# A change to a kernel

A Trainium2 kernel in raw Bass. Each change is traced through the code before it is run; then its result is given, and at the end why.

## The inputs

From the reference program:

~~~python
D_MODEL = 1024
BATCH = 1
SEQ = 1024
DEPTH = 1
DEC_BATCH = 8
DEC_SEQ = 1
PAST_LEN = 8192
PAGE_SIZE = 128
N_META = 16
RET_HEADS = 4
RET_HEAD_DIM = 128
RET_W = RET_HEADS * RET_HEAD_DIM
CONV_CH = D_MODEL - RET_W
CONV_WIDTH = 31
CHUNK = 128
ROPE_BASE = 10000.0
D_FF = ((8 * D_MODEL // 3 + 255) // 256) * 256
IN_COLS = 4 * RET_W + 2 * CONV_CH
EPS = 1e-6
kernel_name = "hymba_retnet_conformer_decode_step"
_drawn_inputs = setup_inputs
def setup_inputs(seed: int = 0) -> dict:
    key = jax.random.key(seed)
    ks = jax.random.split(key, 20)
    f32 = jnp.float32
    nrm = lambda k, shape, s: jax.random.normal(k, shape, f32) * s
    gain = lambda k: 1.0 + nrm(k, (DEPTH, D_MODEL), 0.05)
    return {
        "x_prompt": nrm(ks[0], (BATCH, SEQ, D_MODEL), 1.0),
        "x_sample": nrm(ks[1], (DEC_BATCH, DEC_SEQ, D_MODEL), 1.0),
        "state_ret": nrm(ks[2], (DEPTH, DEC_BATCH, RET_HEADS, RET_HEAD_DIM, RET_HEAD_DIM), 0.1),
        "state_conv": nrm(ks[3], (DEPTH, DEC_BATCH, CONV_WIDTH - 1, CONV_CH), 0.5),
        "meta_tokens": nrm(ks[4], (N_META, D_MODEL), 1.0),
        "norm_mix_pre": gain(ks[5]),
        "norm_mix_post": gain(ks[6]),
        "norm_ffn_pre": gain(ks[7]),
        "norm_ffn_post": gain(ks[8]),
        "w_in": nrm(ks[9], (DEPTH, D_MODEL, IN_COLS), D_MODEL ** -0.5),
        "conv_w": nrm(ks[10], (DEPTH, CONV_WIDTH, CONV_CH), CONV_WIDTH ** -0.5),
        "conv_b": nrm(ks[11], (DEPTH, CONV_CH), 0.02),
        "conv_ln_g": 1.0 + nrm(ks[12], (DEPTH, CONV_CH), 0.05),
        "conv_ln_b": nrm(ks[13], (DEPTH, CONV_CH), 0.02),
        "w_out": nrm(ks[14], (DEPTH, RET_W + CONV_CH, D_MODEL), (RET_W + CONV_CH) ** -0.5),
        "w_ffn_in": nrm(ks[15], (DEPTH, D_MODEL, 2 * D_FF), D_MODEL ** -0.5),
        "w_ffn_out": nrm(ks[16], (DEPTH, D_FF, D_MODEL), D_FF ** -0.5),
    }
def setup_inputs(seed=0):
    import zlib
    import numpy as np
    out = dict(_drawn_inputs(seed))
    spreads = {}
    factors = {'conv_ln_b': 4.899}
    for name, (base, spread) in spreads.items():
        noise = np.random.default_rng([zlib.crc32(name.encode()), seed]).standard_normal(out[name].shape)
        drawn = base * np.exp(spread * noise) if base else spread * noise
        out[name] = __import__('jax').numpy.asarray(drawn.astype(out[name].dtype))
    for name, factor in factors.items():
        out[name] = (out[name] * factor).astype(out[name].dtype)
    return out
~~~

## The kernel

This version passes the check below. Parts that the changes do not touch are left out, as marked.

~~~python
from contextlib import ExitStack
import concourse.bass as bass
from concourse import mybir
ALU = mybir.AluOpType
ACT = mybir.ActivationFunctionType
AX_X = mybir.AxisListType.X
F32 = mybir.dt.float32
F32R = mybir.dt.float32r
P = 128
D = 1024
SEQ = 1024
META = 16
NS = 8
H = 4
DH = 128
RW = H * DH
CC = D - RW
CT = CC // P
CW = 31
DFF = 2816
KT = D // P
EPS = 1e-6
PAST = 8192
ROPE_BASE = 10000.0
T_IN = META + SEQ + NS
T_OUT = SEQ + NS
TILES = SEQ // P
# ... lines 28 to 30 left out
UPAD = CW - 1
UCOLS = UPAD + T_IN
NG = DFF // (2 * P)
SLOTS = 4
FRAW = 3
# ... lines 36 to 44 stand in the diff
N_TAB = 140
def gammas():
    return [1.0 - 2.0 ** (-5.0 - h) for h in range(H)]
def build(nc, x_prompt, x_sample, state_ret, state_conv, meta, n_mix_pre, n_mix_post, n_ffn_pre,
# ... lines 49 to 52 left out
    with ctx:
        def at(name, shape, off, dt=F32):
            return nc.alloc_sbuf_tensor_at(name, shape, dt, offset=off)
        def sem(name):
            return ctx.enter_context(nc.semaphore(name))
# ... lines 58 to 60 left out
        C = B + 2 * half_in
        CTAIL = C + SLOTS * 4096 + SLOTS * 8192
        DD = C + SLOTS * 4096 + FSLOTS * 8192
# ... lines 64 to 88 left out
        state_sb = at("state_sb", [P, H, NS, DH], C)
# ... lines 90 to 93 left out
        fx_hi = at("fx_hi", [P, 2, D], CTAIL, F32R)
        fx_lo = at("fx_lo", [P, 2, D], CTAIL + 8192, F32R)
        mask = at("mask", [P, H, P], CTAIL)
        R = at("R", [P, 2, H, DH], CTAIL + 2048)
        ST = at("ST", [P, 2, H, P], CTAIL + 6144)
        sqj = at("sqj", [P, H, DH], CTAIL + 10240)
        kcol = at("kcol", [P, H, NS], CTAIL + 12288)
        v_s = at("v_s", [NS, H, DH], CTAIL + 14336)
        gain_pre = at("gain_pre", [P, D], CTAIL + 2048)
# ... lines 103 to 108 stand in the diff
        h_sc = at("h_sc", [P, 3, D], A)
        sq3 = at("sq3", [P, D], C + FRAW * 4096)
        u = at("u", [P, CT, UCOLS], DD)
        cacc = at("cacc", [P, 2, SEQ], DD + CT * UCOLS * 4)
        yn = at("yn", [P, 2, CC], DD + CT * UCOLS * 4)
        sg = at("sg", [P, 2, OC], DD + 5 * 4096)
        small = DD + CT * UCOLS * 4 + 2 * SEQ * 4
        t_sm = at("t_sm", [P, N_TAB], small)
        cw = at("cw", [P, CT, CW + 3], small + 608)
        ys = at("ys", [P, CT, NS], small + 1152)
        ysc = at("ysc", [P, CT, NS], small + 1280)
        st = at("st", [P, 160], small + 1408)
        nhalf = at("nhalf", [P, H], small + 2048)
        osT = at("osT", [P, H, NS], small + 2080)
        ost = at("ost", [H * NS, DH], small + 2208)
        h = [at(f"h{t}", [P, D], DD + 4096 * t if t < 5 else h_late + 4096 * (t - 5)) for t in range(9)]
        ident = t_sm[:, 0:P]
        last_u = R[0:CW - 1, 1].rearrange("p a n -> p (a n)")
        new_u = sqj[0:NS, :, :].rearrange("p a n -> p (a n)")
        ps = ctx.enter_context(nc.psum_tensor("ps", [P, 8, 512], F32))
        ps2 = ps[:, :, :].rearrange("p (a b) n -> p a (b n)", b=2)
        s_tab, s_x, s_misc, s_gpre = sem("tables_in"), [sem(f"x_in{t}") for t in range(9)], sem("misc_in"), sem("gain_pre_in")
        s_nh, s_upad = sem("neg_half_set"), sem("u_pad_zeroed")
        s_ss, s_var, s_rstd, s_xs, s_xT, s_xhi, s_xlo = (sem(n) for n in (
            "x_sumsq", "x_var", "x_rstd", "x_scaled", "x_transposed", "xn_hi_done", "xn_lo_done"))
        s_cwT, s_cw, s_scT, s_sp, s_sr, s_ysc = (sem(n) for n in (
            "convw_transposed", "convw_copied", "sconv_transposed", "sprod_done", "sprod_reduced", "ysc_done"))
        raw_in = [sem(f"raw_in{r}") for r in range(SLOTS)]
        s_whi, s_wlo = sem("w_hi_done"), sem("w_lo_done")
        s_job = sem("in_job_done")
# ... lines 139 to 145 stand in the diff
        s_vTt, s_S, s_vtok, s_ktok, s_st, s_O, s_kv, s_R, s_sq, s_red, s_ovar, s_orstd, s_on, s_oT, s_ret, s_rhi, s_rlo = (
            sem(n) for n in ("v_transposed", "scores_done", "v_tok_done", "k_tok_done", "scores_masked", "o_done",
                             "kv_done", "R_done", "o_squared", "o_sumsq", "o_var", "o_rstd", "o_normed",
                             "oT_done", "ret_out", "ret_hi", "ret_lo"))
        s_kcol, s_sgam, s_vb, s_vbd = (sem(n) for n in (
            "k_sample_scaled", "state_decayed", "v_sample_spread", "state_updated"))
        s_rp, s_cpout, s_csout = sem("ret_prompt_out"), sem("conv_prompt_out"), sem("conv_sample_out")
        s_yT, s_bn, s_bna, s_lvar, s_lrstd, s_nm, s_yn, s_ynT, s_cs, s_chi, s_clo = (sem(n) for n in (
            "y_transposed", "bn_stats_done", "bn_aggr_done", "ln_var", "ln_rstd", "ln_shift", "y_normed",
            "yn_transposed", "conv_out", "conv_hi", "conv_lo"))
        s_state = [sem(f"state_in{i}") for i in range(H)]
        s_rsout, s_os, s_osc, s_osT, s_ossq, s_osvar, s_osr, s_osn, s_osb, s_osg, s_oshi, s_oslo = (
            sem(n) for n in ("ret_sample_out", "os_done", "os_copied",
                             "os_transposed", "os_sumsq", "os_var", "os_rstd", "os_normed", "os_back", "os_gated",
                             "os_hi", "os_lo"))
        s_wojob, s_wo = sem("out_job_done"), sem("out_evacuated")
        s_gains = sem("gains_in")
        s_h_in = [sem(f"h_in{t}") for t in range(9)]
        s_mT, s_mss, s_mvar, s_mr, s_mg, s_h, s_hss, s_hvar, s_hr, s_hs, s_hT, s_fhi, s_flo = (sem(n) for n in (
            "mix_transposed", "mix_sumsq", "mix_var", "mix_rstd", "mix_scaled", "h_done", "h_sumsq", "h_var",
            "h_rstd", "h_scaled", "h_transposed", "xf_hi_done", "xf_lo_done"))
        fraw_in = [sem(f"ffn_raw_in{r}") for r in range(FRAW)]
        f_whi, f_wlo = sem("ffn_w_hi"), sem("ffn_w_lo")
        s_gate, s_up, s_silu, s_prod, s_ahi, s_alo, s_down, s_acc, s_accz = (sem(n) for n in (
            "gate_done", "up_done", "silu_done", "act_product", "act_hi_done", "act_lo_done", "down_done",
            "acc_added", "acc_zeroed"))
        s_glast, s_fT, s_fss, s_fvar, s_fr, s_fsc, s_y = (sem(n) for n in (
            "gain_last_in", "ffn_transposed", "ffn_sumsq", "ffn_var", "ffn_rstd", "ffn_scaled", "y_done"))
        s_yout = sem("y_out")
# ... lines 175 to 179 left out
            nc.tensor.matmul(out, hi, mhi, start=first, stop=False)
            nc.tensor.matmul(out, lo, mhi, start=False, stop=False)
            return nc.tensor.matmul(out, hi, mlo, start=False, stop=last)
# ... lines 183 to 194 stand in the diff
        def _(sp):
            sp.dma_start(t_sm[:, :], tab[:, :]).then_inc(s_tab, 16)
# ... lines 197 to 203 left out
            def load_ab(un):
                c0 = 4 * RW + un % 2 * CC + un // 2 * P
                load_unit(un % SLOTS, w_in_v[:, :, c0:c0 + P], un + 1)
            for un in range(SLOTS):
                load_ab(un)
            sp.dma_start(cwrows[0:CW, :], conv_w[0]).then_inc(s_misc, 16)
            sp.dma_start(cwrows[CW:CW + 1, :], conv_b[0:1, :]).then_inc(s_misc, 16)
            sp.dma_start(cwrows[CW + 1:CW + 2, :], ln_g[0:1, :]).then_inc(s_misc, 16)
            sp.dma_start(cwrows[CW + 2:CW + 3, :], ln_b[0:1, :]).then_inc(s_misc, 16)
# ... lines 213 to 215 left out
            sp.dma_start(conv_sample[0, :, 0:CW - 2, :], state_conv[0, :, 1:CW - 1, :]).then_inc(s_csout, 16)
# ... lines 217 to 249 left out
            with sp.Fori(0, NG) as g:
                for r in range(FSLOTS):
                    sp.wait_ge(f_wlo, FSLOTS * g + r + 1)
                    if r < 4:
                        src = w_gu_v[:, :, bass.ds(g * (2 * P) + (r // 2) * P + (r % 2) * DFF, P)]
                        dst = f_raw[:, r % FRAW, :].rearrange("p (k n) -> p k n", k=KT)
                    else:
                        src = w_ffn_out[0, bass.ds(g * (2 * P) + (r - 4) * P, P), :]
                        dst = f_raw[:, r % FRAW, :]
                    sp.dma_start(dst, src).then_inc(fraw_in[r % FRAW], 16)
            sp.wait_ge(s_up, 6 * NG)
            sp.dma_start(g_last[:, :], n_ffn_post[0:1, :].to_broadcast([P, D])).then_inc(s_glast, 16)
            for t in range(9):
                c0, n = OUT_TILES[t]
                sp.wait_ge(s_y, t + 1)
                dst = y_prompt[0, c0:c0 + n, :] if t < TILES else y_sample[:, 0, :]
                sp.dma_start(dst, o_last[0:n, t, :]).then_inc(s_yout, 16)
# ... lines 267 to 271 left out
        def _(pool):
            g = nc.gpsimd
            def power(dst, src, wait, count, done):
                pool.wait_ge(wait, count)
                g.tensor_tensor(dst, src, nhalf[0:src.shape[0], 0:src.shape[1]], ALU.pow).then_inc(done, 1)
            pool.sem_inc(s_alo, 2)
            g.memset(nhalf[:, :], -0.5).then_inc(s_nh, 1)
            g.memset(u[:, :, 0:UPAD], 0.0).then_inc(s_upad, 1)
            pool.wait_ge(s_nh, 1)
# ... lines 281 to 286 stand in the diff
                c0, n = IN_CHUNKS[c]
                dst = (qT if un < H else kT)[:, un % H, c0:c0 + n]
                sw = swp[:, j % 2, 0:n]
                pool.wait_ge(s_sw, 2 * (j + 1))
                g.tensor_tensor(sw, sw, rope[:, 1, c0:c0 + n], ALU.mult).then_inc(s_sws, 1)
# ... lines 292 to 297 stand in the diff
                power(st[0:m, q + 1:q + 2], st[0:m, q:q + 1], s_lvar, n + 1, s_lrstd)
            def conv_hi(n):
                c0, m = OUT_TILES[n]
                pool.wait_ge(s_cs, CT * (n + 1))
# ... lines 302 to 328 stand in the diff
            def h_power(t):
                n = OUT_TILES[t][1]
                power(st[0:n, 141 + t:142 + t], st[0:n, 132 + t:133 + t], s_hvar, t + 1, s_hr)
            for step in range(9 + 3):
                t = step - 1
                if 0 <= t < 9:
# ... lines 335 to 337 left out
                    g.tensor_tensor(h[t][0:n, :], h[t][0:n, :], tmp3[0:n, t % 2, :], ALU.add).then_inc(s_h, 1)
# ... lines 339 to 362 left out
        def _(act):
# ... lines 364 to 372 left out
            def x_square(t):
# ... lines 374 to 377 left out
                s.activation(junk0[0:n, :], x_st[0:n, t, :], ACT.Square,
                             accum_out=st[0:n, t:t + 1]).then_inc(s_ss, 1)
            def x_hi(t):
                act.wait_ge(s_xT, t + 1)
                src = ps2[:, t % 4, :].rearrange("p (k n) -> p k n", k=KT)
                if t == 0:
                    s.copy(xn_hi[:, :, 0:META], src[:, :, 0:META])
                    s.copy(xn_hi[:, :, META + SEQ:T_IN], src[:, :, META:META + NS]).then_inc(s_xhi, 1)
                else:
                    c0 = META + (t - 1) * P
                    s.copy(xn_hi[:, :, c0:c0 + P], src).then_inc(s_xhi, 1)
            def w_split_hi(n):
                act.wait_ge(raw_in[n % SLOTS], 16 * (n // SLOTS + 1))
                m = n - SLOTS
                if 0 <= m < N_IN - SLOTS:
                    act.wait_ge(s_job, 3 * (m + 1))
                if N_IN - SLOTS <= m < N_IN:
                    act.wait_ge(s_job, 3 * N_IN - SLOTS + m - (N_IN - SLOTS) + 1)
                elif m >= N_IN:
                    act.wait_ge(s_wojob, 3 * (m - N_IN + 1))
                s.copy(w_hi[:, n % SLOTS, :], raw[:, n % SLOTS, :]).then_inc(s_whi, 1)
# ... lines 399 to 403 left out
                x_hi(t)
            act.wait_ge(s_cwT, 1)
# ... lines 406 to 411 stand in the diff
                if un < 8:
                    kind, r = un % 2, un // 2
                for c, (c0, n) in enumerate(IN_CHUNKS):
                    j = 3 * un + c
                    jg = 3 * r + c
                    act.wait_ge(s_job, j + 1)
                    src = ps[:, in_bank(un, c), 0:n]
                    if kind == 0:
                        s.copy(u[:, r, UPAD + c0:UPAD + c0 + n], src).then_inc(s_ab, 1)
                    elif kind == 1:
                        if jg >= 2:
                            act.wait_ge(s_glu, jg - 1)
                        s.activation(swp[:, jg % 2, 0:n], src, ACT.Sigmoid).then_inc(s_ab, 1)
                    elif kind <= 3:
                        jj = j - 24
                        act.wait_ge(s_glu, 12)
                        if jj >= 2:
                            act.wait_ge(s_rot, jj - 1)
                        s.copy(swp[0:64, j % 2, 0:n], src[64:128]).then_inc(s_sw, 1)
# ... lines 431 to 436 stand in the diff
                c0, n = IN_CHUNKS[j // H]
                act.wait_ge(s_job, 3 * (N_IN - SLOTS) + j + 1)
# ... lines 439 to 444 stand in the diff
            s.copy(v_s[:, :, :], ps[0:NS, 2, :].rearrange("p (a n) -> p a n", a=H)).then_inc(s_vs, 1)
            s.copy(ST[0:META, 0], ps[0:META, 0, :].rearrange("p (a n) -> p a n", a=H)).then_inc(s_vm, 1)
            def v_tok(n):
                c0 = META + n * P
                act.wait_ge(s_vTt, n + 1)
                s.copy(vT[:, :, c0:c0 + P], ps[:, 0, :].rearrange("p (a n) -> p a n", a=H)).then_inc(s_vtok, 1)
            def ret_hi(i):
                a, b = RET_SPLITS[i]
                act.wait_ge(s_ret, b)
                s.copy(mix_hi[:, 0:H, a * P:b * P], gT[:, :, META + a * P:META + b * P]).then_inc(s_rhi, 1)
            def y_norm(n):
                m = P if n < TILES else NS
                q = 80 + 3 * (n % 2)
# ... lines 458 to 463 stand in the diff
                m = P if n < TILES else NS
                c0 = META + n * P
# ... lines 466 to 487 stand in the diff
                if n >= 1:
# ... lines 489 to 519 stand in the diff
                act.wait_ge(fraw_in[r % FRAW], 16 * (r // FRAW + 1))
                act.wait_ge(s_wojob, 3 * (N_OUT - SLOTS + r + 1))
                s.copy(w_hi[:, r, :], f_raw[:, r % FRAW, :]).then_inc(f_whi, 1)
            for m in range(N_OUT):
                for c, (c0, w) in enumerate(OUT_CHUNKS):
                    act.wait_ge(s_wojob, 3 * m + c + 1)
                    s.copy(mixT[:, m, c0:c0 + w], ps[:, in_bank(m, c), 0:w]).then_inc(s_wo, 1)
                if m + SLOTS < N_OUT:
                    w_split_hi(N_IN + SLOTS + m)
# ... lines 529 to 534 left out
            def mix_sum(t):
# ... lines 536 to 541 left out
                s.activation(sq3[0:n, :], ps2[0:n, t % 2, :], ACT.Square,
                             accum_out=st[0:n, 96 + t:97 + t]).then_inc(s_mss, 1)
            def h_sum(t):
# ... lines 545 to 551 left out
                s.activation(sq3[0:n, :], h[t][0:n, :], ACT.Square,
                             accum_out=st[0:n, 123 + t:124 + t]).then_inc(s_hss, 1)
# ... lines 554 to 566 left out
            def ffn_hi(slot, raw_slot, count):
                act.wait_ge(fraw_in[raw_slot], count)
                dst = w_hi[:, slot, :] if slot < SLOTS else fx_hi[:, slot - SLOTS, :]
# ... lines 570 to 590 left out
            for t in range(9):
                c0, n = OUT_TILES[t]
                act.wait_ge(s_fT, t + 1)
                s.activation(ps2[0:n, 2 + t % 2, :], ps2[0:n, t % 2, :], ACT.Square,
                             accum_out=st[0:n, 86 + 3 * (t % 2):87 + 3 * (t % 2)]).then_inc(s_fss, 1)
        @block.vector
        def _(dve):
# ... lines 598 to 608 left out
            def x_scale(t):
# ... lines 610 to 613 left out
                v.scalar_tensor_tensor(out=xs_st[0:n, t % 3, :], in0=x_st[0:n, t, :],
                                       scalar=st[0:n, 20 + t:21 + t], in1=gain_pre[0:n, :],
                                       op0=ALU.mult, op1=ALU.mult).then_inc(s_xs, 1)
            def x_lo(t):
                dve.wait_ge(s_xhi, t + 1)
                src = ps2[:, t % 4, :].rearrange("p (k n) -> p k n", k=KT)
                if t == 0:
                    v.tensor_tensor(xn_lo[:, :, 0:META], src[:, :, 0:META],
                                    xn_hi[:, :, 0:META].bitcast(F32), ALU.subtract)
                    v.tensor_tensor(xn_lo[:, :, META + SEQ:T_IN], src[:, :, META:META + NS],
                                    xn_hi[:, :, META + SEQ:T_IN].bitcast(F32), ALU.subtract).then_inc(s_xlo, 1)
# ... lines 625 to 628 left out
            def w_split_lo(n):
                dve.wait_ge(s_whi, n + 1)
# ... lines 631 to 648 stand in the diff
            for t in range(9):
                if t + 1 < 9:
# ... lines 651 to 657 left out
            for ct in range(CT):
                for j in range(2):
                    src = ps[:, 6 + ct // 2, (ct % 2) * 240 + j * 120:(ct % 2) * 240 + (j + 1) * 120]
                    v.tensor_tensor(sprod[:, ct, 4 * j:4 * j + 4, :], src.rearrange("p (b w) -> p b w", b=4),
                                    cw[:, ct, 0:CW - 1].unsqueeze(1).to_broadcast([P, 4, CW - 1]),
                                    ALU.mult).then_inc(s_sp, 1)
            dve.wait_ge(s_sp, 8)
            v.tensor_reduce(ysc[:, :, :], sprod[:, :, :, :], AX_X, ALU.add).then_inc(s_sr, 1)
            dve.wait_ge(s_sr, 1)
            v.tensor_tensor(ysc[:, :, :], ysc[:, :, :],
                            cw[:, :, CW:CW + 1].to_broadcast([P, CT, NS]), ALU.add).then_inc(s_ysc, 1)
            for n in range(LEADS):
                w_split_lo(n)
            tap = 0
            for un in range(N_IN - SLOTS):
# ... lines 673 to 676 left out
                for c, (c0, n) in enumerate(IN_CHUNKS):
                    j = 3 * un + c
                    jg = 3 * r + c
                    if kind == 1:
# ... lines 681 to 684 left out
                        v.tensor_tensor(uu, uu, swp[:, jg % 2, 0:n], ALU.mult).then_inc(s_glu, 1)
                    elif kind in (2, 3):
# ... lines 687 to 692 left out
                        v.tensor_tensor(rc[:, jj % 2, 0:n], ps[:, in_bank(un, c), 0:n],
                                        rope[:, 0, c0:c0 + n], ALU.mult).then_inc(s_t1, 1)
                    if un == 7 and c == 2:
                        dve.wait_ge(s_glu, 12)
                        dve.wait_ge(s_ysc, 1)
                        for ct in range(CT):
# ... lines 699 to 711 stand in the diff
            v.tensor_tensor(ST[0:META, 1], ps[0:META, 1, :].rearrange("p (a n) -> p a n", a=H),
                            t_sm[0:META, C_DECMETA:C_DECMETA + H].unsqueeze(2).to_broadcast([META, H, DH]),
                            ALU.mult).then_inc(s_km, 1)
            def state_update(b):
                dve.wait_ge(s_vb, b + 1)
                dve.wait_ge(s_sgam, H)
                dve.wait_ge(s_kcol, 1)
                for hh in range(H):
                    sv = state_sb[:, hh, b, :]
                    ins = v.scalar_tensor_tensor(out=sv, in0=ps[:, 7, hh * DH:(hh + 1) * DH],
                                                 scalar=kcol[:, hh, b:b + 1], in1=sv, op0=ALU.mult, op1=ALU.add)
                ins.then_inc(s_vbd, 1)
            def mask_scores(n):
# ... lines 725 to 729 left out
                v.tensor_tensor(ST[:, n % 2], ps[:, 2, :].rearrange("p (a n) -> p a n", a=H),
                                mask[:, :, :], ALU.mult).then_inc(s_st, 1)
# ... lines 732 to 742 left out
            def ret_lo(i):
                a, b = RET_SPLITS[i]
                dve.wait_ge(s_rhi, i + 1)
                v.tensor_tensor(mix_lo[:, 0:H, a * P:b * P], gT[:, :, META + a * P:META + b * P],
                                mix_hi[:, 0:H, a * P:b * P].bitcast(F32), ALU.subtract).then_inc(s_rlo, 1)
            def ln_stats(n):
                m = P if n < TILES else NS
                dve.wait_ge(s_yT, n + 1)
                v.bn_stats(st[0:m, 72:78], ps[0:m, y_bank(n), :]).then_inc(s_bn, 1)
                dve.wait_ge(s_bn, n + 1)
                v.bn_aggr(st[0:m, 78:80], st[0:m, 72:78]).then_inc(s_bna, 1)
                dve.wait_ge(s_bna, n + 1)
                q = 80 + 3 * (n % 2)
                if n >= 2:
                    dve.wait_ge(s_yn, n - 1)
                v.tensor_scalar(st[0:m, q:q + 1], st[0:m, 79:80], 1.0, EPS, ALU.mult, ALU.add).then_inc(s_lvar, 1)
            def ln_shift(n):
                m = P if n < TILES else NS
                q = 80 + 3 * (n % 2)
                dve.wait_ge(s_lrstd, n + 1)
                v.tensor_scalar(st[0:m, q + 2:q + 3], st[0:m, 78:79], st[0:m, q + 1:q + 2], -1.0,
                                ALU.mult, ALU.mult).then_inc(s_nm, 1)
            def conv_lo(n):
                dve.wait_ge(s_chi, n + 1)
                c0, m = OUT_TILES[n]
                src = u[:, :, META + c0:META + c0 + P] if n < TILES else ys[:, :, :]
                v.tensor_tensor(mix_lo[:, H:KT, c0:c0 + m], src, mix_hi[:, H:KT, c0:c0 + m].bitcast(F32),
                                ALU.subtract).then_inc(s_clo, 1)
            dve.wait_ge(s_kv, 1)
            v.tensor_copy(R[:, 0], ps[:, 4, :].rearrange("p (a n) -> p a n", a=H)).then_inc(s_R, 1)
            mask_scores(0)
            k_tok(0)
            gam = gammas()
            for n in range(TILES):
# ... lines 777 to 788 stand in the diff
                    dve.wait_ge(s_cpout, 16)
                for hh in range(H):
                    ins = v.scalar_tensor_tensor(out=R[:, (n + 1) % 2, hh, :], in0=R[:, n % 2, hh, :],
# ... lines 792 to 842 stand in the diff
                            ALU.subtract).then_inc(s_oslo, 1)
            def f_split_lo(slot, raw_slot, count):
# ... lines 845 to 848 left out
            for n in range(N_IN + SLOTS, N_IN + N_OUT):
                w_split_lo(n)
# ... lines 851 to 853 left out
            def mix_var(t):
                n = OUT_TILES[t][1]
                dve.wait_ge(s_mss, t + 1)
                v.tensor_scalar(st[0:n, 105 + t:106 + t], st[0:n, 96 + t:97 + t], 1.0 / D, EPS,
                                ALU.mult, ALU.add).then_inc(s_mvar, 1)
# ... lines 859 to 934 left out
        def _(pe):
            mm = nc.tensor.matmul
            tr = pe.transpose
# ... lines 938 to 1005 left out
            def load_chunk(n):
# ... lines 1007 to 1019 left out
                else:
                    pe.wait_ge(s_ret, n - 2)
                for hh in range(H):
                    tr(ps[:, 1, hh * DH:(hh + 1) * DH], kT[:, hh, c], ident)
                if n >= 1:
                    pe.wait_ge(s_st, n)
                for hh in range(H):
                    ins = mm(ps[:, 2, hh * P:(hh + 1) * P], kT[:, hh, c], qT[:, hh, c],
                             start=True, stop=True)
                ins.then_inc(s_S, 1)
            def o_back(n):
                c = slice(META + n * P, META + (n + 1) * P)
                pe.wait_ge(s_on, n + 1)
                pe.wait_ge(s_ktok, min(n + 3, TILES))
                if n >= 1:
                    pe.wait_ge(s_ret, n)
                for hh in range(H):
# ... lines 1037 to 1061 stand in the diff
                ins.then_inc(s_yT, 1)
# ... lines 1063 to 1082 stand in the diff
                                 qT[:, hh, META + SEQ + b:META + SEQ + b + 1], start=True, stop=True)
                ins.then_inc(s_os, 1)
            pe.wait_ge(s_km, 1)
            pe.wait_ge(s_vm, 1)
            pe.wait_ge(s_smc, 2)
            kv(ST[:, 1], ST[:, 0], META)
# ... lines 1089 to 1106 stand in the diff
                if n == 0:
                    pe.wait_ge(s_smc, 2)
                if n >= 2:
                    pe.wait_ge(s_on, n - 1)
                for hh in range(H):
                    out = ps[:, o_bank(n), hh * DH:(hh + 1) * DH]
                    mm(out, ST[:, n % 2, hh, :], vT[:, hh, c], start=True, stop=False)
                    ins = mm(out, qT[:, hh, c], R[:, n % 2, hh, :], start=False, stop=True)
# ... lines 1115 to 1140 stand in the diff
                pe.wait_ge(s_rlo, sum(a < min(last, TILES) for a, _ in RET_SPLITS))
                if c == 0:
                    pe.wait_ge(s_R, TILES + 1)
                    pe.wait_ge(s_cs, CT * TILES)
                if c == 2:
                    pe.wait_ge(s_oslo, 1)
                    pe.wait_ge(s_cs, CT * (TILES + 1))
            project(6, 8, None, s_wo, OUT_CHUNKS, mix_hi, mix_lo, s_wojob, mix_ready)
            pe.wait_ge(s_wo, CREDIT_AB + 3 * N_OUT)
            def mix_back(t):
                c0, n = OUT_TILES[t]
                if t >= 2:
                    pe.wait_ge(s_mg, t - 1)
                for k in range(KT):
                    ins = tr(ps2[0:n, t % 2, k * P:(k + 1) * P], mixT[:, k, c0:c0 + n], ident)
# ... lines 1156 to 1205 left out
def tables():
# ... lines 1207 to 1210 left out
    scale = float(DH) ** -0.5
# ... lines 1212 to 1246 left out
~~~

## The check

Each version is built for the chip and then run in the instruction-level simulator with its race detector on. The run must end, and the outputs must be finite and agree with the reference within bounds. A version can fail by a data race, a semaphore race, a deadlock, NaN or inf, wrong values, a read of memory that it has not written, or a refusal by the build. The simulator fills memory that was never written with NaN and refuses most reads of bytes that still belong to an earlier tile. The race detector takes semaphore waits and drains, with what follows from them, as order. Queue order serves between TensorE's matmuls and transposes, except in the row-tile case below; on another engine it does not order a compute instruction's write after an earlier compute instruction's read, whatever the distance. It also counts as data races, when nothing orders them, two engines on one PSUM bank and 32-partition quadrant, reads included; two matmuls from different row tiles of one tiling mode into one bank and quadrant; and two Pool instructions in which different Q7 cores both read or both write the same 16 partitions, the cores being counted from each operand's start partition. A wait on an engine's compute instruction covers its earlier compute instructions. Most reads of SBUF or PSUM bytes last written under another tensor's name are refused, padding included.

## Change 1, to the kernel above

~~~diff
--- before.py
+++ after.py
@@ -36,9 +36,9 @@
 FSLOTS = 6
 N_IN = 24
 N_OUT = 8
-TAPS = CT * CW
+TAPS = (CT - 1) * CW
 OUT_TILES = [(i * P, P) for i in range(TILES)] + [(SEQ, NS)]
-EARLY_LN = 5
+LN_STEPS = [(0,), (1,), (2,), (3,), (4,), (5,), (6, 7), (8,)]
 RET_SPLITS = [(0, 4), (4, 6), (6, TILES)]
 LEADS = 2
 C_DECEND, C_DECMETA, C_EPS = 128, 132, 136
@@ -103,6 +103,7 @@
         sconv = at("sconv", [4 * (CW - 1), 2, CC], CTAIL + 6144)
         sprod = at("sprod", [P, CT, NS, CW - 1], CTAIL + 10240)
         cwrows = at("cwrows", [CW + 3, CC], CTAIL + 14080)
+        tapp = at("tapp", [P, 2, SEQ], CTAIL + 6144)
         gain_mp = at("gain_mp", [P, D], CTAIL)
         gain_fp = at("gain_fp", [P, D], CTAIL + 4096)
         tmp3 = at("tmp3", [P, 2, D], CTAIL + 8192)
@@ -139,7 +140,7 @@
         s_ab, s_t1, s_vg = sem("ab_evacuated"), sem("qk_times_cos"), sem("vg_evacuated")
         s_sg, s_glu, s_sw, s_rot = sem("sigmoid_done"), sem("glu_done"), sem("qk_swapped"), sem("qk_rotated")
         s_sws = sem("swapped_times_sin")
-        s_tap = sem("conv_tap_done")
+        s_tap, s_ptap, s_pprod = sem("conv_tap_done"), sem("tile0_tap_summed"), sem("tile0_tap_product")
         s_ysd = sem("sample_conv_done")
         s_smT, s_smc, s_vs, s_vm, s_km = (sem(n) for n in (
             "small_rows_transposed", "conv_rows_copied", "v_sample_done", "v_meta_done", "k_meta_done"))
@@ -183,12 +184,7 @@
         def o_bank(n):
             return 3 + 2 * (n % 2)
         def y_bank(t):
-            return 6 if t < EARLY_LN else 3 * (t % 2)
-        def z_bank(t):
-            return 7 if t < EARLY_LN else 2 + 2 * (t % 2)
-        def ln_tiles(n):
-            a = 2 * (n - TILES) + EARLY_LN
-            return tuple(t if 0 <= t < EARLY_LN else None for t in (a, a + 1))
+            return 7 if t < 5 else 6
         def rows_of(t):
             return META + NS if t == 0 else P
         @block.sync
@@ -281,6 +277,14 @@
             for t in range(9):
                 n = rows_of(t)
                 power(st[0:n, 20 + t:21 + t], st[0:n, 10 + t:11 + t], s_var, t + 1, s_rstd)
+            def pool_tap(k):
+                pool.wait_ge(s_pprod, k + 1)
+                if k >= 2:
+                    pool.wait_ge(s_ptap, k - 1)
+                dst = u[:, 0, META:META + SEQ] if k == CW - 1 else cacc[:, 1, :]
+                g.tensor_tensor(dst, cacc[:, 1, :], tapp[:, k % 2, :], ALU.add).then_inc(s_ptap, 1)
+            for k in range(1, 18):
+                pool_tap(k)
             pool.wait_ge(s_misc, 7 * 16)
             for j in range(24):
                 un, c = divmod(j, 3)
@@ -292,6 +296,9 @@
                 pool.wait_ge(s_sws, j + 1)
                 pool.wait_ge(s_t1, CREDIT_AB + j + 1)
                 g.tensor_tensor(dst, rc[:, j % 2, 0:n], sw, ALU.add).then_inc(s_rot, 1)
+                if j % 2:
+                    pool_tap(18 + j // 2)
+            pool_tap(CW - 1)
             def ln_power(n):
                 m = P if n < TILES else NS
                 q = 80 + 3 * (n % 2)
@@ -302,27 +309,25 @@
                 src = u[:, :, META + c0:META + c0 + P] if n < TILES else ys[:, :, :]
                 g.tensor_copy(mix_hi[:, H:KT, c0:c0 + m], src).then_inc(s_chi, 1)
             gam = gammas()
+            for hh in range(H):
+                pool.wait_ge(s_state[hh], 16)
+                g.tensor_scalar(state_sb[:, hh], state_sb[:, hh], gam[hh], None, ALU.mult).then_inc(s_sgam, 1)
+            conv_hi_steps = {5: (0, 1), 6: (2, 3, 4), 7: (5, 6)}
             for n in range(TILES):
-                ta, tb = ln_tiles(n)
-                if ta is not None:
-                    ln_power(ta)
                 power(st[:, 32:36], st[:, 28:32], s_ovar, n + 1, s_orstd)
-                for hh in (2 * n, 2 * n + 1):
-                    if hh < H:
-                        pool.wait_ge(s_state[hh], 16)
-                        g.tensor_scalar(state_sb[:, hh], state_sb[:, hh], gam[hh], None, ALU.mult).then_inc(s_sgam, 1)
-                if tb is not None:
-                    if ta is not None and ta >= 1:
-                        conv_hi(ta - 1)
-                    ln_power(tb)
-                    if ta is not None:
-                        conv_hi(ta)
-            for n in range(EARLY_LN, TILES + 1):
-                ln_power(n)
-                if n == EARLY_LN + 1:
+                if n == 7:
                     power(st[0:H * NS, 61:62], st[0:H * NS, 60:61], s_osvar, 1, s_osr)
-                conv_hi(n - 1)
-            conv_hi(TILES)
+                if n == 5:
+                    pool.wait_ge(s_job, 3 * N_IN)
+                for i, t in enumerate(LN_STEPS[n]):
+                    ln_power(t)
+                    if n == 6 and i == 0:
+                        conv_hi(2)
+                for t in conv_hi_steps.get(n, ()):
+                    if not (n == 6 and t == 2):
+                        conv_hi(t)
+            conv_hi(7)
+            conv_hi(8)
             def mix_power(t):
                 n = OUT_TILES[t][1]
                 power(st[0:n, 114 + t:115 + t], st[0:n, 105 + t:106 + t], s_mvar, t + 1, s_mr)
@@ -406,6 +411,19 @@
             s.copy(cw[:, :, :], ps[:, 2, 0:CT * (CW + 3)].rearrange("p (a n) -> p a n", a=CT)).then_inc(s_cw, 1)
             for n in range(LEADS):
                 w_split_hi(n)
+            def tap_product(k):
+                w = CW - 1 - k
+                win = u[:, 0, META + w:META + w + SEQ]
+                if k == 0:
+                    act.wait_ge(s_glu, 3)
+                    s.activation(cacc[:, 1, :], win, ACT.Identity, bias=cw[:, 0, CW:CW + 1],
+                                 scale=cw[:, 0, w:w + 1]).then_inc(s_pprod, 1)
+                else:
+                    if k == 1:
+                        act.wait_ge(s_sr, 1)
+                    if k >= 3:
+                        act.wait_ge(s_ptap, k - 2)
+                    s.activation(tapp[:, k % 2, :], win, ACT.Copy, scale=cw[:, 0, w:w + 1]).then_inc(s_pprod, 1)
             for un in range(N_IN - SLOTS):
                 w_split_hi(un + LEADS)
                 kind, r = divmod(un, 4)
@@ -431,6 +449,12 @@
                         s.copy(swp[64:128, j % 2, 0:n], src[0:64]).then_inc(s_sw, 1)
                     else:
                         s.copy(vT[:, r, c0:c0 + n], src).then_inc(s_vg, 1)
+                    if 2 <= un < 8:
+                        tap_product(3 * (un - 2) + c)
+                    elif 24 <= j < 48 and j % 2:
+                        tap_product(18 + (j - 24) // 2)
+                    elif j == 48:
+                        tap_product(CW - 1)
             w_split_hi(N_IN - 2)
             w_split_hi(N_IN - 1)
             def g_silu(j):
@@ -439,6 +463,7 @@
                 act.wait_ge(s_rot, 24)
                 s.activation(gT[:, j % H, c0:c0 + n], ps[:, 6, 0:n], ACT.Silu).then_inc(s_vg, 1)
             g_silu(0)
+            act.wait_ge(s_ptap, CW - 1)
             act.wait_ge(s_smT, 1)
             s.copy(last_u, ps[0:CW - 1, 4, :]).then_inc(s_smc, 1)
             s.copy(new_u, ps[0:NS, 5, :]).then_inc(s_smc, 1)
@@ -458,6 +483,9 @@
                 act.wait_ge(s_nm, n + 1)
                 if n >= 2:
                     act.wait_ge(s_ynT, n - 1)
+                if n == 0:
+                    act.wait_ge(s_tap, TAPS)
+                    act.wait_ge(s_ptap, CW - 1)
                 s.activation(yn[0:m, n % 2, :], ps[0:m, y_bank(n), :], ACT.Identity,
                              bias=st[0:m, q + 2:q + 3], scale=st[0:m, q + 1:q + 2]).then_inc(s_yn, 1)
             def y_silu(n):
@@ -466,22 +494,17 @@
                 act.wait_ge(s_ynT, n + 1)
                 for ct in range(CT):
                     dst = u[:, ct, c0:c0 + P] if n < TILES else ys[:, ct, :]
-                    s.activation(dst, ps[:, z_bank(n), ct * P:ct * P + m], ACT.Silu,
+                    s.activation(dst, ps[:, 7, ct * P:ct * P + m], ACT.Silu,
                                  bias=cw[:, ct, CW + 2:CW + 3], scale=cw[:, ct, CW + 1:CW + 2]).then_inc(s_cs, 1)
             g_silu(1)
             v_tok(0)
             for n in range(TILES):
                 if n + 1 < TILES:
                     v_tok(n + 1)
-                ta, tb = ln_tiles(n)
+                if n >= 1:
+                    y_silu(LN_STEPS[n][0] - 1)
                 if n < 5:
                     g_silu(2 * n + 2)
-                if ta == 1:
-                    act.wait_ge(s_os, 1)
-                    s.copy(osT[:, :, :], ps[:, 7, 0:H * NS].rearrange("p (a n) -> p a n", a=H)).then_inc(s_osc, 1)
-                if ta is not None:
-                    y_silu(ta - 1)
-                    y_norm(ta)
                 act.wait_ge(s_O, n + 1)
                 if n == 0:
                     act.wait_ge(s_csout, 32)
@@ -489,31 +512,32 @@
                     act.wait_ge(s_red, n)
                 s.activation(sqj[:, :, :], ps[:, o_bank(n), :].rearrange("p (a n) -> p a n", a=H),
                              ACT.Square).then_inc(s_sq, 1)
+                if n == 5:
+                    act.wait_ge(s_os, 1)
+                    s.copy(osT[:, :, :], ps[:, 7, 0:H * NS].rearrange("p (a n) -> p a n", a=H)).then_inc(s_osc, 1)
+                if n == 7:
+                    act.wait_ge(s_osT, 1)
+                    s.activation(ost[:, :], ps[0:H * NS, 0, 0:P], ACT.Square,
+                                 accum_out=st[0:H * NS, 59:60]).then_inc(s_ossq, 1)
+                y_norm(LN_STEPS[n][0])
                 if n < 5:
                     g_silu(2 * n + 3)
-                if tb is not None:
-                    if tb >= 1:
-                        y_silu(tb - 1)
-                    y_norm(tb)
                 if n == 5:
                     ret_hi(0)
+                if n == 6:
+                    y_silu(6)
+                    y_norm(7)
+                    w_split_hi(N_IN)
                 if n == 7:
+                    act.wait_ge(s_osr, 1)
+                    s.activation(ost[:, :], ps[0:H * NS, 0, 0:P], ACT.Copy,
+                                 scale=st[0:H * NS, 61:62]).then_inc(s_osn, 1)
                     ret_hi(1)
-            for n in range(EARLY_LN, TILES + 1):
-                if n == EARLY_LN + 1:
-                    act.wait_ge(s_osT, 1)
-                    s.activation(ost[:, :], ps[0:H * NS, 5, P:2 * P], ACT.Square,
-                                 accum_out=st[0:H * NS, 59:60]).then_inc(s_ossq, 1)
-                if n == EARLY_LN + 2:
-                    act.wait_ge(s_osr, 1)
-                    s.activation(ost[:, :], ps[0:H * NS, 5, P:2 * P], ACT.Copy,
-                                 scale=st[0:H * NS, 61:62]).then_inc(s_osn, 1)
-                y_norm(n)
-                y_silu(n - 1)
-                if n == EARLY_LN:
-                    ret_hi(2)
-                w_split_hi(N_IN + n - EARLY_LN)
-            y_silu(TILES)
+                    w_split_hi(N_IN + 1)
+                    y_silu(8)
+            ret_hi(2)
+            w_split_hi(N_IN + 2)
+            w_split_hi(N_IN + 3)
             act.wait_ge(s_osg, 1)
             s.copy(mix_hi[:, 0:H, SEQ:T_OUT], osT[:, :, :]).then_inc(s_oshi, 1)
             def f_split_hi_first(r):
@@ -631,18 +655,17 @@
                 v.tensor_tensor(w_lo[:, n % SLOTS, :], raw[:, n % SLOTS, :],
                                 w_hi[:, n % SLOTS, :].bitcast(F32), ALU.subtract).then_inc(s_wlo, 1)
             def conv_tap(k):
-                pair, i = divmod(k, 2 * CW)
-                w, ct, a = CW - 1 - i // 2, 2 * pair + i % 2, i % 2
+                ct, w = 1 + k // CW, CW - 1 - k % CW
                 win = u[:, ct, META + w:META + w + SEQ]
-                if k >= 2:
-                    dve.wait_ge(s_tap, k - 1)
+                if k >= 1:
+                    dve.wait_ge(s_tap, k)
                 if w == CW - 1:
                     dve.wait_ge(s_glu, 3 * (ct + 1))
-                    v.tensor_scalar(cacc[:, a, :], win, cw[:, ct, w:w + 1], cw[:, ct, CW:CW + 1],
+                    v.tensor_scalar(cacc[:, 0, :], win, cw[:, ct, w:w + 1], cw[:, ct, CW:CW + 1],
                                     ALU.mult, ALU.add).then_inc(s_tap, 1)
                 else:
-                    dst = win if w == 0 else cacc[:, a, :]
-                    v.scalar_tensor_tensor(out=dst, in0=win, scalar=cw[:, ct, w:w + 1], in1=cacc[:, a, :],
+                    v.scalar_tensor_tensor(out=win if w == 0 else cacc[:, 0, :], in0=win,
+                                           scalar=cw[:, ct, w:w + 1], in1=cacc[:, 0, :],
                                            op0=ALU.mult, op1=ALU.add).then_inc(s_tap, 1)
             dve.wait_ge(s_gpre, 16)
             x_var(0)
@@ -699,13 +722,14 @@
                             v.scalar_tensor_tensor(out=ys[:, ct, :], in0=u[:, ct, UPAD + META + SEQ:UCOLS],
                                                    scalar=cw[:, ct, CW - 1:CW], in1=ysc[:, ct, :],
                                                    op0=ALU.mult, op1=ALU.add).then_inc(s_ysd, 1)
-                    for _ in range(0 if un < 4 else 2 if un < 16 else 3):
+                    for _ in range(0 if un < 4 else 2):
                         if tap < TAPS:
                             conv_tap(tap)
                             tap += 1
             w_split_lo(N_IN - 2)
             w_split_lo(N_IN - 1)
             dve.wait_ge(s_rot, 24)
+            dve.wait_ge(s_ptap, CW - 1)
             v.tensor_scalar(kcol[:, :, :], kT[:, :, META + SEQ:T_IN], float(DH) ** -0.5, None,
                             ALU.mult).then_inc(s_kcol, 1)
             dve.wait_ge(s_smT, 1)
@@ -777,12 +801,13 @@
                 if n + 1 < TILES:
                     mask_scores(n + 1)
                     k_tok(n + 1)
-                if 2 <= n < 6:
-                    state_update(2 * n - 4)
-                ta, tb = ln_tiles(n)
-                if ta is not None:
-                    ln_stats(ta)
-                    ln_shift(ta)
+                if 1 <= n < 5:
+                    state_update(2 * n - 2)
+                dve.wait_ge(s_sq, n + 1)
+                v.tensor_reduce(st[:, 24:28], sqj[:, :, :], AX_X, ALU.add).then_inc(s_red, 1)
+                dve.wait_ge(s_red, n + 1)
+                v.scalar_tensor_tensor(out=st[:, 28:32], in0=st[:, 24:28], scalar=1.0 / DH,
+                                       in1=t_sm[:, C_EPS:C_EPS + H], op0=ALU.mult, op1=ALU.add).then_inc(s_ovar, 1)
                 dve.wait_ge(s_kv, n + 2)
                 dve.wait_ge(s_R, n + 1)
                 if n == 0:
@@ -792,51 +817,44 @@
                                                  scalar=gam[hh] ** P, in1=ps[:, 4, hh * DH:(hh + 1) * DH],
                                                  op0=ALU.mult, op1=ALU.add)
                 ins.then_inc(s_R, 1)
-                dve.wait_ge(s_sq, n + 1)
-                v.tensor_reduce(st[:, 24:28], sqj[:, :, :], AX_X, ALU.add).then_inc(s_red, 1)
-                dve.wait_ge(s_red, n + 1)
-                v.scalar_tensor_tensor(out=st[:, 28:32], in0=st[:, 24:28], scalar=1.0 / DH,
-                                       in1=t_sm[:, C_EPS:C_EPS + H], op0=ALU.mult, op1=ALU.add).then_inc(s_ovar, 1)
-                if tap < TAPS:
-                    for _ in range(4):
-                        conv_tap(tap)
-                        tap += 1
                 dve.wait_ge(s_orstd, n + 1)
                 c0 = META + n * P
                 v.tensor_tensor(qT[:, :, c0:c0 + P], ps[:, o_bank(n), :].rearrange("p (a n) -> p a n", a=H),
                                 st[:, 32:36].unsqueeze(2).to_broadcast([P, H, DH]), ALU.mult).then_inc(s_on, 1)
-                if 2 <= n < 6:
-                    state_update(2 * n - 3)
-                if tb is not None:
-                    ln_stats(tb)
-                    if ta is not None and ta >= 1:
-                        conv_lo(ta - 1)
-                    ln_shift(tb)
+                ln_stats(LN_STEPS[n][0])
+                if n == 7:
+                    dve.wait_ge(s_ossq, 1)
+                    v.tensor_scalar(st[0:H * NS, 60:61], st[0:H * NS, 59:60], 1.0 / DH, EPS,
+                                    ALU.mult, ALU.add).then_inc(s_osvar, 1)
+                ln_shift(LN_STEPS[n][0])
+                if 1 <= n < 5:
+                    state_update(2 * n - 1)
                 if n >= 1:
                     ret_out(n - 1)
                 if n == 5:
                     ret_lo(0)
+                    conv_lo(0)
+                if n == 6:
+                    ln_stats(7)
+                    conv_lo(1)
+                    ln_shift(7)
+                    conv_lo(2)
+                    w_split_lo(N_IN)
                 if n == 7:
+                    conv_lo(3)
+                    conv_lo(4)
                     ret_lo(1)
-                if tb is not None and ta is not None:
-                    conv_lo(ta)
+                    w_split_lo(N_IN + 1)
+            conv_lo(5)
             ret_out(TILES - 1)
-            for n in range(EARLY_LN, TILES + 1):
-                ln_stats(n)
-                if n >= EARLY_LN + 1:
-                    conv_lo(n - 2)
-                ln_shift(n)
-                if n == EARLY_LN:
-                    ret_lo(2)
-                w_split_lo(N_IN + n - EARLY_LN)
-                if n == EARLY_LN + 1:
-                    dve.wait_ge(s_ossq, 1)
-                    v.tensor_scalar(st[0:H * NS, 60:61], st[0:H * NS, 59:60], 1.0 / DH, EPS,
-                                    ALU.mult, ALU.add).then_inc(s_osvar, 1)
-            conv_lo(TILES - 1)
-            conv_lo(TILES)
+            ret_lo(2)
+            w_split_lo(N_IN + 2)
+            conv_lo(6)
+            w_split_lo(N_IN + 3)
+            conv_lo(7)
+            conv_lo(8)
             dve.wait_ge(s_osb, 1)
-            v.tensor_tensor(osT[:, :, :], ps[:, 5, 2 * P:2 * P + H * NS].rearrange("p (a n) -> p a n", a=H),
+            v.tensor_tensor(osT[:, :, :], ps[:, 0, 2 * P:2 * P + H * NS].rearrange("p (a n) -> p a n", a=H),
                             gT[:, :, META + SEQ:T_IN], ALU.mult).then_inc(s_osg, 1)
             dve.wait_ge(s_oshi, 1)
             v.tensor_tensor(mix_lo[:, 0:H, SEQ:T_OUT], osT[:, :, :], mix_hi[:, 0:H, SEQ:T_OUT].bitcast(F32),
@@ -1037,25 +1055,25 @@
                     ins = tr(ps[:, 1, hh * P:(hh + 1) * P], qT[:, hh, c], ident)
                 ins.then_inc(s_oT, 1)
             def v_spread(b):
-                if b == 0:
+                if b % 2 == 0:
                     pe.wait_ge(s_vs, 1)
+                    pe.wait_ge(s_cs, CT * (b // 2 + 1))
                 else:
-                    pe.wait_ge(s_vbd, b)
+                    pe.wait_ge(s_yn, (b + 1) // 2 + 1)
                 mm(ps[:, 7, :], ident[0:NS, b:b + 1].to_broadcast([NS, P]), v_s[:, :, :],
                    start=True, stop=True).then_inc(s_vb, 1)
             def y_tok(n):
                 m = P if n < TILES else NS
                 if n == 0:
                     pe.wait_ge(s_tap, TAPS)
+                    pe.wait_ge(s_ptap, CW - 1)
                     pe.wait_ge(s_ysd, CT)
+                elif n < 5:
+                    pe.wait_ge(s_vbd, 2 * n - 1)
+                elif n == 5:
                     pe.wait_ge(s_vg, CREDIT_AB + 24)
-                elif n < EARLY_LN:
+                else:
                     pe.wait_ge(s_yn, n)
-                elif n < EARLY_LN + 2:
-                    pe.wait_ge(s_vtok, TILES)
-                    pe.wait_ge(s_on, TILES)
-                else:
-                    pe.wait_ge(s_yn, n - 1)
                 for ct in range(CT):
                     src = u[:, ct, META + n * P:META + (n + 1) * P] if n < TILES else ys[:, ct, :]
                     ins = tr(ps[0:m, y_bank(n), ct * P:(ct + 1) * P], src, ident)
@@ -1063,20 +1081,18 @@
             def y_back(n):
                 m = P if n < TILES else NS
                 pe.wait_ge(s_yn, n + 1)
-                if n == 0:
+                if 1 <= n < 5:
+                    pe.wait_ge(s_vbd, 2 * n)
+                elif n == 5:
                     pe.wait_ge(s_osc, 1)
-                elif n < EARLY_LN:
+                elif n > 5:
                     pe.wait_ge(s_cs, CT * n)
-                elif n < EARLY_LN + 2:
-                    pe.wait_ge(s_st, TILES)
-                    pe.wait_ge(s_R, TILES + 1)
-                else:
-                    pe.wait_ge(s_cs, CT * (n - 1))
                 for ct in range(CT):
-                    ins = tr(ps[:, z_bank(n), ct * P:ct * P + m], yn[0:m, n % 2, ct * P:(ct + 1) * P], ident[0:m, 0:m])
+                    ins = tr(ps[:, 7, ct * P:ct * P + m], yn[0:m, n % 2, ct * P:(ct + 1) * P], ident[0:m, 0:m])
                 ins.then_inc(s_ynT, 1)
             def sample_o():
                 pe.wait_ge(s_vbd, NS)
+                pe.wait_ge(s_cs, CT * 5)
                 for hh in range(H):
                     for b in range(NS):
                         ins = mm(ps[:, 7, hh * NS + b:hh * NS + b + 1], state_sb[:, hh, b, :],
@@ -1089,18 +1105,18 @@
             load_chunk(0)
             for n in range(TILES):
                 c = slice(META + n * P, META + (n + 1) * P)
-                ta, tb = ln_tiles(n)
                 if n + 1 < TILES:
                     load_chunk(n + 1)
+                if n >= 1:
+                    y_back(LN_STEPS[n][0] - 1)
+                if n == 7:
+                    pe.wait_ge(s_osc, 1)
+                    pe.wait_ge(s_vtok, TILES)
+                    tr(ps[0:H * NS, 0, 0:P], osT[:, :, :].rearrange("p a n -> p (a n)"), ident).then_inc(s_osT, 1)
                 if n < 5:
                     g_job(2 * n + 2)
-                if 2 <= n < 6:
-                    v_spread(2 * n - 4)
-                if ta == 1:
-                    sample_o()
-                if ta is not None:
-                    y_back(ta - 1)
-                    y_tok(ta)
+                if 1 <= n < 5:
+                    v_spread(2 * n - 2)
                 pe.wait_ge(s_st, n + 1)
                 pe.wait_ge(s_vtok, n + 1)
                 pe.wait_ge(s_R, n + 1)
@@ -1115,26 +1131,22 @@
                 ins.then_inc(s_O, 1)
                 pe.wait_ge(s_ktok, n + 1)
                 kv(kT[:, :, c], vT[:, :, c], P)
+                if n == 5:
+                    sample_o()
+                y_tok(LN_STEPS[n][0])
                 if n < 5:
                     g_job(2 * n + 3)
-                if 2 <= n < 6:
-                    v_spread(2 * n - 3)
-                if tb is not None:
-                    if tb >= 1:
-                        y_back(tb - 1)
-                    y_tok(tb)
+                if 1 <= n < 5:
+                    v_spread(2 * n - 1)
                 if n >= 1:
                     o_back(n - 1)
+                if n == 6:
+                    y_back(6)
+                    y_tok(7)
+            y_back(8)
             o_back(TILES - 1)
-            for n in range(EARLY_LN, TILES + 1):
-                y_tok(n)
-                y_back(n - 1)
-                if n == EARLY_LN:
-                    pe.wait_ge(s_osc, 1)
-                    tr(ps[0:H * NS, 5, P:2 * P], osT[:, :, :].rearrange("p a n -> p (a n)"), ident).then_inc(s_osT, 1)
             pe.wait_ge(s_osn, 1)
-            tr(ps[:, 5, 2 * P:2 * P + H * NS], ost[:, :], ident[0:H * NS, 0:H * NS]).then_inc(s_osb, 1)
-            y_back(TILES)
+            tr(ps[:, 0, 2 * P:2 * P + H * NS], ost[:, :], ident[0:H * NS, 0:H * NS]).then_inc(s_osb, 1)
             def mix_ready(c):
                 last = -(-(OUT_CHUNKS[c][0] + OUT_CHUNKS[c][1]) // P)
                 pe.wait_ge(s_clo, last)
~~~

### Trace

1. Hunks in order.
- Constants: `TAPS` becomes 93, and `LN_STEPS` replaces `EARLY_LN`.
- `tapp` is placed at CTAIL+6144, 8192 bytes.
- New semaphores `s_ptap` and `s_pprod`.
- `y_bank` is 7 for t<5, else 6. `z_bank` is gone and bank 7 is used.
- Pool: `pool_tap`, an early `s_sgam` loop, new LN and conv_hi order.
- Scalar: `tap_product`, new order for y_silu, y_norm, osT, ost and w_split_hi.
- Vector: `conv_tap` on tiles 1..3 with `cacc[:,0]`, and a new order that puts sq before R and moves conv_lo, ret_lo and w_split_lo.
- PE: new waits in v_spread, y_tok, y_back and sample_o. The `osT`/`ost` transposes move from bank 5 to bank 0. `project` is not touched.

2. `tapp` bytes: CTAIL+6144 to 14336. They cover `sconv`, `sprod`, 256 bytes of `cwrows`, later `ST`, `sqj` and `kcol`; `v_s` starts at 14336. The first write (k=1) follows `act.wait_ge(s_sr, 1)`, after the sprod reduce, and scalar passed `s_cwT` earlier. The later owners are written after `s_ptap` 30: scalar waits before `last_u`/`new_u`/`ST`, vector before `kcol`. Closed.

3. Tap counts. Products: un 2..7 give k=0..17, odd j 25..47 give 18..29, and j=48 gives 30, so `s_pprod` ends at 31. Pool runs k=1..17, then 18..29 at its odd j, then 30, so `s_ptap` ends at 30 = CW-1. First trip: k=1 waits pprod 2 and adds `tapp[:,1]` to `cacc[:,1]`. Middle: product 20 waits ptap 18, made at pool j=1, while scalar stands at jj=5. Last: product 30 waits ptap 28, made at pool j=21. No cycle. Slot k%2 is reused only after ptap k-2.

4. Does scalar read the zeroed pad unordered? Windows with w<14 reach pad columns. These have k≥17 and wait ptap 15 or more, from a Pool instruction behind the memset. `cw`, written by scalar, is ordered through vector's sprod work and `s_glu` 3. The final Pool write covers u columns 16..1039; the sample product reads from column 1070. Closed.

5. Vector taps: units 4..19 offer 96 places for 93 taps. ct=1 waits glu 6 at un=4, ct=2 starts at un 9 and ct=3 at un 14. Each tap waits the one before through `s_tap`. All are issued before the retention loop, so dropping the loop's taps is consistent.

6. Bank 7, n=1: y_back(0) after yn 1; v_spread(0) after cs 4; y_tok(1) after vbd 1; v_spread(1) after yn 2. n=4: y_back(3) after vbd 6, v_spread(6) after cs 16, y_tok(4) after vbd 7, v_spread(7) after yn 5. n=5: y_back(4) after vbd 8, sample_o after cs 20. n=6: y_back(5) after `s_osc`. Every write follows the previous reader. Bank 6: y_tok(5) waits `CREDIT_AB + 24`, the last g_silu, and later tiles wait yn.

7. Deadlock in the loop? At n=1 scalar runs y_silu(0), g_silu(4), square, y_norm(1), g_silu(5). PE runs y_back(0), g_job(4), v_spread(0), o, kv, y_tok(1), g_job(5), v_spread(1). Vector runs state_update(0), sq, ovar, R, on, LN, state_update(1). Each wait is met by work already issued. At n=6 pool's conv_hi(2) needs cs 12, long met, before ln_power(7). At n=7 osT precedes o on PE, `s_ossq` precedes `s_osvar`, and pool then goes to ln_power(8). y_silu(8) waits y_back(8), which waits yn 9 and cs 32, both earlier. No cycle appears. The SP lines that feed `raw_in` for unit 24 are left out, so w_split_hi(24) at n=6 cannot be traced to its load.

8. Scratch in `st`: bn_aggr(1) overwriting 78:79 follows yT 2, which follows vbd 1, an instruction after ln_shift(0). Later tiles follow yn. `st[:,24:28]` is rewritten only after an `s_orstd` wait. Conv_hi(0) now runs at n=5, after `pool.wait_ge(s_job, 3 * N_IN)`, so the projections have read their inputs.

9. The new home of `ost`: `tr(ps[0:H * NS, 0, 0:P], ...)` waits vtok 8, so the v_tok reads of bank 0 are over. The second transpose waits `s_osn`. Vector then reads `ps[:, 0, 2 * P:2 * P + H * NS]` for `s_osg`, at its very tail, after conv_lo(8).

10. What does PE do after that second transpose? It enters `project(6, 8, ...)`. Question: does the first write of bank 0 by an output job follow vector's read? `mix_ready(0)` asks for clo, rlo, `s_R` 9 and cs 32. Neither `s_osg` nor `s_oslo` is among them; `s_oslo` is waited only at `c == 2`. With clo and rlo for c=0 only early tiles are needed, and cs 32 is y_silu(7), inside n=7. Vector's read comes after conv_lo(5), ret_out(7), ret_lo(2), w_split_lo(27) and conv_lo(8).

11. So the answer depends on `in_bank(0, 0)`. Its definition is left out. The scalar evacuates `ps[:, in_bank(m, c), 0:w]` for three chunks of each unit, while banks 6 and 7 serve other work beside the input jobs. A two-deep set of three in banks 0..5, beginning with bank 0, is the plain reading but is not proved. With it, output job (0, 0) writes bank 0 over all 128 partitions while vector reads bank 0. In the old code the read lay in bank 5, reached only after c==2's `s_oslo`. If unit 0 instead takes banks 3..5, bank 0 is first written behind that wait and the fault vanishes.

12. A second gap of the same kind. o_back(7) writes bank 1, whose reader is presumably ret_out(7) (body left out). Formerly ret_out(7) preceded ln_shift(7), so cs 32 covered it. Now ln_shift(8), conv_lo(5) and cs 32 can all come before ret_out(7), so an output job for c=1 in bank 1 may lack an order, since only c==2 waits `s_oslo`.

13. The Trainium skill's PSUM page says that any pairing of two engines on one bank and 32-partition quadrant at once collides, disjoint columns included. The read at columns 256..287 gets no shelter from its position.

14. Weighing. The tap pipeline, bank 7 hand-offs and loop order close. The open places are the hidden SP load order (a possible hang at n=6) and bank 0 (with bank 1) handed from the sample normalization to the output projection without a wait. The second is backed by printed waits, given the likely bank mapping. The forecast is a PSUM data race between PE's first output job and vector's late read.

Verdict before the run: it fails with a data race (chance of passing: 33 in 100).

### Result

The version failed with a data race.

~~~text
PsumBankConflict: PSUM bank conflict (core 0): PE WRITE(ps) and the earlier DVE READ(ps) both use PSUM bank 1, partitions 0-31, and nothing orders them: the earlier instruction is DVE instruction #357 and engine PE is only synchronized with DVE instructions through #356.
Prior Instruction I-2343 : DVE TensorTensor wait:S[vg_evacuated]>=30 out=[dt.float32@gT_61_set+912:[[4192, 128], [1048, 4], [1, 128]]] in=[dt.float32@ps_set+512:[[4096, 128], [1, 512]], dt.float32@gT_61_set+912:[[4192, 128], [1048, 4], [1, 128]]] op=AluOpType.mult  update:S[ret_out]++1
Current Instruction I-4760 :  PE Matmult wait:S[out_evacuated]>=R[PE_tmp_4757] out=[dt.float32@ps_set+512:[[4096, 128], [1, 344]]] in=[dt.float32r@mix_hi_51_set+344:[[8256, 128], [1, 344]], dt.float32r@w_hi_73_set:[[4096, 128], [1, 128]]] start_tensor_calc=True stop_tensor_calc=False tile_size=(128, 128) tile_position=(0, 0) 
~~~

## Trying a fix

Step 12 found it: DVE #357 is `ret_out(7)`, since `gT` offset 912 is META + 7*128, and PE's bank-1 write over columns 344..687 is output job c=1. Steps 9 to 11 give the bank-0 twin; waiting for `s_osg`, the later DVE read, covers both.

~~~diff
--- before.py
+++ after.py
@@ -1154,4 +1154,5 @@
                 if c == 0:
                     pe.wait_ge(s_R, TILES + 1)
+                    pe.wait_ge(s_osg, 1)
                     pe.wait_ge(s_cs, CT * TILES)
                 if c == 2:
~~~

`s_osg` follows `ret_out(7)` and the read of bank 0 in the vector queue, so every output job comes after both. Its own inputs, `s_osb`, `s_chi` 9 and weight splits 24 to 27, need no output job in the printed code, so no cycle appears. The left-out SP loads could still hide one, or a race on reused SBUF after the projection; the run had already reached the output jobs, which favours a pass. Chance of passing: 83 in 100.

The patched version passed the check.

The run confirms that `s_osg` at `c == 0` removes the race on bank 1, the only one reported; the bank-0 half was not tested alone, and the patched version was not run on a chip. The numbers 344..687 in the fix's first paragraph are the token columns read from `mix_hi`; within bank 1 the write covers columns 0..343. The wait puts both Vector reads before the output jobs by real order. That chunk 0 writes bank 0 first is inferred, since `in_bank` is left out. It gives up overlap between the first output jobs and Vector's tail. `s_cs` there could go as redundant, because `s_osg` follows `conv_lo(8)`, and so `s_chi` 9 and `s_cs` 36. The forecast's doubt about left-out loads was a guess, and the run showed no hang or race from them.

## Why change 1 failed

The rule is the check's: two engines may not use one PSUM bank and 32-partition quadrant unordered, reads included. Before the change, `ret_out(TILES - 1)` stood before the late LN loop, so the count of `s_clo` that chunk 1 waits for already covered it. The sample read stood in bank 5, behind the `s_oslo` wait of `c == 2`.

The Trainium skill's PSUM page says that colliding reads return wrong data. A run on a chip could give wrong values if the accesses meet, or if the write precedes the read (not run).

The trace in hindsight. The verdict was right. Step 12 decided it, naming the reported pair. Step 14 put bank 0 first; the message reports bank 1.

Step 2 slips: it puts `last_u` among "The later owners" of `tapp`. It is `R[0:CW - 1, 1]`, at CTAIL+4096 to 6144, just below `tapp`.

Steps 11 and 12 rested on the unprinted `in_bank` and `ret_out`; the message confirms bank 1 for chunk 1. Step 7's doubt about the load feeding unit 24 is settled: the patched version keeps that order and ends.

To carry over. When a change moves the last reader of a PSUM bank behind the instruction whose count the bank's next writer waits for, recount that wait and check that it still reaches the reader.
